# A change to a kernel

A Trainium2 kernel in raw Bass. Each change is traced through the code before it is run; then its result is given, and at the end why.

## The inputs

From the reference program:

~~~python
D_MODEL = 2048
BATCH = 1
SEQ = 256
DEPTH = 1
GRID_W = 64
CTX_LEN = 256
N_MIXERS = 3
N_LAYERS_A = (DEPTH + 2) // N_MIXERS
N_LAYERS_B = (DEPTH + 1) // N_MIXERS
N_LAYERS_C = DEPTH // N_MIXERS
NORM_EPS = 1e-6
ROPE_THETA = 10000.0
SSM_D_INNER = 2 * D_MODEL
SSM_HEAD_DIM = 64
SSM_HEADS = SSM_D_INNER // SSM_HEAD_DIM
SSM_STATE = 128
SSM_GROUPS = 8
SSM_CONV = 3
SSM_CHUNK = 128
SSM_CONV_DIM = SSM_D_INNER + 2 * SSM_GROUPS * SSM_STATE
SSM_IN_DIM = SSM_D_INNER + SSM_CONV_DIM + 2 * SSM_HEADS
HEAD_DIM = 128
WIN_HEADS = D_MODEL // HEAD_DIM
WIN_KV_HEADS = 4
WINDOW = 128
BLOCK = 128
DIFF_HEADS = D_MODEL // (2 * HEAD_DIM)
MOE_GROUPS = 4
MOE_EXPERTS_PER_GROUP = 8
MOE_EXPERTS = MOE_GROUPS * MOE_EXPERTS_PER_GROUP
MOE_TOP_K = 2
MOE_D_FF = D_MODEL // 4
MOE_BLOCK = 128
F32 = jnp.float32
kernel_name = "hybrid_ssd_swa_diffattn_hmoe_dit"
~~~

The reference program's inputs, by name, type and shape:

~~~text
x: float32 [1, 256, 2048]
c: float32 [1, 2048]
ctx: float32 [1, 256, 2048]
c_ctx: float32 [2048]
ada_w: float32 [1, 2048, 12288]
ada_b: float32 [1, 12288]
norm_g: float32 [1, 2, 2048]
ssm_w_in: float32 [1, 2048, 10368]
ssm_conv_w: float32 [1, 3, 6144]
ssm_conv_b: float32 [1, 6144]
ssm_a_log: float32 [1, 2, 64]
ssm_dt_bias: float32 [1, 2, 64]
ssm_d: float32 [1, 64]
ssm_norm_g: float32 [1, 4096]
ssm_w_out: float32 [1, 4096, 2048]
win_w_qkv: float32 [0, 2048, 3072]
win_q_g: float32 [0, 128]
win_k_g: float32 [0, 128]
win_sinks: float32 [0, 16]
win_w_out: float32 [0, 2048, 2048]
diff_w_qkv: float32 [0, 2048, 6144]
diff_q_g: float32 [0, 128]
diff_k_g: float32 [0, 128]
diff_lam: float32 [0, 4, 128]
diff_subln_g: float32 [0, 256]
diff_w_out: float32 [0, 2048, 2048]
moe_w_group: float32 [1, 2048, 4]
moe_b_group: float32 [1, 4]
moe_w_expert: float32 [1, 2048, 32]
moe_b_expert: float32 [1, 32]
moe_w_gate: float32 [1, 32, 2048, 512]
moe_w_up: float32 [1, 32, 2048, 512]
moe_w_down: float32 [1, 32, 512, 2048]
~~~

## The kernel

This version passes the check below. Parts that the changes do not touch are left out, as marked.

~~~python
from contextlib import ExitStack
import numpy as np
import concourse.bass as bass
from concourse import mybir
F32 = mybir.dt.float32
F32R = mybir.dt.float32r
I32 = mybir.dt.int32
U32 = mybir.dt.uint32
ALU = mybir.AluOpType
ACT = mybir.ActivationFunctionType
AX_X = mybir.AxisListType.X
P = 128
EPS = 1e-6
NEG = -1.0e30
CHUNKS = [("B", 0), ("C", 0), ("x", 0), ("z", 0), ("z", 1), ("x", 1), ("z", 2), ("z", 3), ("x", 2), ("x", 3)]
# ... lines 16 to 20 left out
NADA = 8
ADA_STEP = {0: 0, 1: 1, 2: 2, 3: 3, 5: 4, 6: 5, 7: 6, 8: 7}
LOADS = [("w", 0)] + [t for n in range(NCH - 1) for t in [("w", n + 1)] + ([("a", ADA_STEP[n])] if n in ADA_STEP else [])]
RAW = 3
SLOTS = 64
def build(nc, t):
    D = t["x"].shape[2]
    L = t["x"].shape[1]
    LC = t["ctx"].shape[1]
    T = L + LC
    KC = D // P
    TT = L // P
    DI = t["ssm_norm_g"].shape[1]
    IC = DI // P
    HEADS = t["ssm_d"].shape[1]
    CD = t["ssm_conv_w"].shape[2]
    GN = (CD - DI) // 2
    GROUPS = GN // P
    R = HEADS // GROUPS
    GC = IC // GROUPS
# ... lines 41 to 45 left out
    ADA1 = 2 * KC
    ADA2 = 4 * KC
# ... lines 48 to 52 left out
    DT_POS = 4 * NB1 // 2
# ... lines 54 to 57 left out
    HALF = R // 2
# ... lines 59 to 61 left out
    WC = 3 * P
# ... lines 63 to 71 left out
    def w_in_at(g, n):
        kind, c = CHUNKS[n]
        return {"z": Z0 + 512 * g + P * c, "x": X0 + 512 * g + P * c, "B": B0 + P * g, "C": C0 + P * g}[kind]
    def conv_col(g, n):
        kind, c = CHUNKS[n]
        return {"x": GC * g + c, "B": IC + g, "C": IC + GROUPS + g}[kind]
    with ExitStack() as ctx:
        def sb(name, shape, dt=F32):
            return ctx.enter_context(nc.sbuf_tensor(name, shape, dt))
        def sem(name):
            return ctx.enter_context(nc.semaphore(name))
        ident = sb("ident", [P, P])
        ones = sb("ones", [P, P])
# ... lines 85 to 88 left out
        packs = sb("packs", [P, 3, P])
        adab = packs[:, 0, 0:96]
        g0col, g1col = packs[:, 1, 96:112], packs[:, 1, 112:128]
        ngcol = packs[:, 2, 96:128]
        tapc = sb("tapc", [P, 4, 48])
        cvec = sb("cvec", [P, KC, 2])
# ... lines 95 to 97 left out
        sel = sb("sel", [P, 2])
        arow = sb("arow", [P, 512])
# ... lines 100 to 113 left out
        def at(name, kb, shape, dt=F32):
            size = int(np.prod(shape[1:])) * 4
            assert kb * KB + size <= ARENA, name
            return nc.alloc_sbuf_tensor_at(name, shape, dt, offset=base + int(kb * KB))
        hTh = at("hTh", 0, [P, KC, T], F32R)
        hTl = at("hTl", 32, [P, KC, T], F32R)
        raw = at("raw", 64, [P, RAW, D])
        whi = at("whi", 88, [P, 2, D], F32R)
        wlo = at("wlo", 104, [P, 2, D], F32R)
        xtok = at("xtok", 120, [P, 4, 512])
        xdtf = at("xdtf", 128, [P, TT, 512])
        xwf = at("xwf", 132, [P, TT, 512])
        bc = at("bc", 136, [P, R, L])
        ce = at("ce", 144, [P, R, L])
        wts = at("wts", 152, [P, R, WC])
        zs = at("zs", 164, [P, GC, L])
        dx = at("dx", 168, [P, GC, L])
        st = at("st", 172, [P, 2, 512])
# ... lines 132 to 136 left out
        th = at("th", 184, [P, 2, T])
        slx = at("slx", 188, [P, 2, T])
        cbm = at("cbm", 192, [P, 2, WC])
        ybuf = at("ybuf", 195, [P, 2, L])
        xrows = at("xrows", 120, [P, 4, D])
        xnT = at("xnT", 152, [P, KC, T])
        prow = at("prow", 184, [P, 3, P])
        sqr0 = at("sqr0", 186, [P, D])
        dtw = at("dtw", 120, [P, 8, T])
        a1rows = at("a1rows", 186, [P, 2, 512])
        cpad = at("cpad", 194, [P, KC, 32])
        drow = at("drow", 196, [P, HEADS])
        yraw = at("yraw", 0, [P, IC, L])
        yh = at("yh", 32, [P, IC, L], F32R)
# ... lines 151 to 157 stand in the diff
        shift_b = at("shift_b", 180, [P, D])
        x1 = at("x1", 0, [P, TT, D])
        h2 = at("h2", 16, [P, TT, D])
# ... lines 161 to 177 left out
        wt = [at(f"wt{j}", kb, [P, D]) for j, kb in enumerate((88, 96, 104, 112, 152, 160, 168, 176, 120, 128, 136, 144))]
# ... lines 179 to 184 left out
        slot = at("slot", 193.5, [P, P])
        itab = at("itab", 188, [1, 3 * P], I32)
        hdn = at("hdn", 190, [P, FC, SLOTS])
        blkdiag = at("blkdiag", 191, [P, 2, P])
        gtanh = at("gtanh", 191, [P, FC, SLOTS])
        gsil = at("gsil", 192, [P, FC, SLOTS])
# ... lines 191 to 199 stand in the diff
        s_const = sem("s_const")
        s_raw = [sem(f"s_raw{i}") for i in range(RAW)]
        s_ptr = sem("s_ptr")
# ... lines 203 to 210 left out
        s_ada = [sem(f"s_adaq{i}") for i in range(4)]
        s_bT = sem("s_bT")
        s_h = sem("s_h")
        s_hh = sem("s_hh")
        s_hl = sem("s_hl")
# ... lines 216 to 221 stand in the diff
        s_th = sem("s_th")
        s_prod = sem("s_prod")
        s_T = sem("s_T")
# ... lines 225 to 243 left out
        s_ebc = sem("s_ebc")
        s_wts = sem("s_wts")
        s_ce = sem("s_ce")
# ... lines 247 to 265 stand in the diff
        s_yt = sem("s_yt")
        s_yh = sem("s_yh")
        s_yl = sem("s_yl")
        s_a2 = sem("s_a2")
# ... lines 270 to 318 left out
        def a_view(slot):
            return raw[:, slot, :].rearrange("p (k n) -> p k n", k=4)
        def w_view(ring, slot):
            return ring[:, slot, :].rearrange("p (k n) -> p k n", k=KC)
        def raw_of(pos):
            return pos % RAW
        def raw_count(idx3, pos):
            return 16 * (idx3 + pos // RAW + 1)
        POS = {x: i for i, x in enumerate(LOADS)}
        def group_raw(g):
            return PRE // RAW + (len(LOADS) // RAW) * g
        @block.sync
        def _(sp):
            def front_load(pos):
                if pos == DT_POS:
                    src = w_in[:, :, DT0:DT0 + P]
                    sp.dma_start(w_view(raw, pos % RAW), src).then_inc(s_raw[pos % RAW], 16)
                    return
                a = pos - (pos > DT_POS)
                sp.dma_start(a_view(pos % RAW), ada_tile(A1_ORDER[a // 4], a % 4)).then_inc(s_raw[pos % RAW], 16)
            def front_free(pos):
                if pos == DT_POS:
                    sp.wait_ge(s_lo, 1)
                    return
                for i in range(4):
                    sp.wait_ge(s_ada[i], pos - (pos > DT_POS) + 1)
            for pos in range(PRE):
                if pos == RAW:
                    sp.dma_start(xrows[:, 0:2, :], t["x"][0].rearrange("(t p) d -> p t d", p=P)).then_inc(s_x, 16)
                    sp.dma_start(xrows[:, 2:4, :], t["ctx"][0].rearrange("(t p) d -> p t d", p=P)).then_inc(s_x, 16)
                if pos >= RAW:
                    front_free(pos - RAW)
                front_load(pos)
            def slot_free(g, pos, first):
                if pos >= RAW:
                    (kind, n), bg = LOADS[pos - RAW], g
                elif not first:
                    (kind, n), bg = LOADS[pos - RAW + len(LOADS)], g - 1
                else:
                    front_free(PRE - RAW + pos)
                    return
# ... lines 360 to 366 stand in the diff
                    if kind == "w" and CHUNKS[n] == ("z", 0):
                        src = w_in[:, :, bass.ds(g * 256 + g * 256, P)]
                    elif kind == "w":
                        src = w_in[:, :, bass.ds(w_in_at(g, n), P)]
                    else:
                        src = ada_tile(2 * g + (NB1 + n // 4), n % 4)
                    sp.dma_start(a_view(raw_of(pos)) if kind == "a" else w_view(raw, raw_of(pos)), src).then_inc(s_raw[raw_of(pos)], 16)
            group_loads(0, first=True)
            with sp.Fori(1, GROUPS) as g:
                group_loads(g)
            def y_load(g):
                for i in range(2):
# ... lines 379 to 386 stand in the diff
            for k in range(IC):
                if k < RAW:
                    bk, bn = LOADS[len(LOADS) - RAW + k]
# ... lines 390 to 396 stand in the diff
                if k == 2:
                    y_load(GROUPS - 1)
                    sp.wait_ge(s_fin2, IC)
# ... lines 400 to 403 left out
            sp.wait_ge(s_yl, IC)
            sp.wait_ge(s_yss, IC)
# ... lines 406 to 413 left out
            sp.wait_ge(s_wo, IC)
# ... lines 415 to 439 left out
            for q in range(4 * TT):
                nb, tt = q % 4, q // 4
                sp.wait_ge(s_acc2, nblk * (4 * TT) + (4 + q + 1))
                sp.dma_start(t["out"][0, tt * P:(tt + 1) * P, nb * 512:nb * 512 + 512], x1[:, tt, nb * 512:nb * 512 + 512]).then_inc(s_out[q % 2], 16)
# ... lines 444 to 446 left out
        def _(pool):
            pool.memset(ident[:, :], 0.0).then_inc(s_const, 1)
            pool.memset(ones[:, :], 1.0).then_inc(s_const, 1)
# ... lines 450 to 460 left out
            for i in range(2):
                rows = slice(HEADS * i, HEADS * (i + 1))
                pool.dma_start(cum_d[rows, :], dtw[rows, 6, 0:L]).then_inc(s_yst[i], 16)
# ... lines 464 to 470 left out
            def group_io(s):
# ... lines 472 to 474 left out
                for c in range(GC):
                    pool.wait_ge(s_fin2, GC * s + c + 1)
                    pool.dma_start(y_d[bass.ds(512 * s + P * c, P), :], ybuf[:, c % 2, :]).then_inc(s_yst[c % 2], 16)
# ... lines 478 to 487 left out
            pool.wait_ge(s_fin2, IC)
            for i, dst in enumerate((gate_b, shift_b, scale_b)):
                pool.dma_start(dst[:, :], mod_d[KC * i:KC * i + KC, :].rearrange("a b -> (a b)").partition_broadcast(P)).then_inc(s_modb, 16)
            for k in range(IC):
                if k % GC == 0:
                    pool.wait_ge(s_yld[k // GC], 16)
# ... lines 494 to 500 left out
            pool.wait_ge(s_wo, IC)
# ... lines 502 to 509 left out
        def _(act):
            ab = t["ada_b"][0].rearrange("(a b) -> a b", b=P)
            cw = t["ssm_conv_w"][0].rearrange("s (a b) -> (s a) b", b=P)
            col = lambda v: v.rearrange("(a b) -> a b", b=P)
            act.dma_start(prow[96:112, 0, :], col(t["c"][0])).then_inc(s_pack, 16)
            act.dma_start(prow[112:128, 0, :], col(t["c_ctx"])).then_inc(s_pack, 16)
            act.dma_start(prow[0:96, 0, :], ab).then_inc(s_pack, 16)
            act.dma_start(prow[0:96, 1, :], cw[0:96, :]).then_inc(s_pack, 16)
            act.dma_start(prow[96:112, 1, :], col(t["norm_g"][0, 0])).then_inc(s_pack, 16)
            act.dma_start(prow[112:128, 1, :], col(t["norm_g"][0, 1])).then_inc(s_pack, 16)
            act.dma_start(prow[0:48, 2, :], cw[96:144, :]).then_inc(s_pack, 16)
            act.dma_start(prow[48:96, 2, :], col(t["ssm_conv_b"][0])).then_inc(s_pack, 16)
            act.dma_start(prow[96:128, 2, :], col(t["ssm_norm_g"][0])).then_inc(s_pack, 16)
# ... lines 523 to 526 left out
            act.activation(cth[:, :, :], cvec[:, :, :], ACT.Tanh).then_inc(s_cvec, 1)
# ... lines 528 to 536 left out
            for tt in range(4):
                act.activation(xrows[:, tt, :], xrows[:, tt, :], ACT.Copy, scale=rstd[:, tt:tt + 1]).then_inc(s_xn, 1)
            def round_rows(j):
                for k in range(4 * j, 4 * j + 4):
                    act.wait_ge(s_h, 2 * k + 2)
                    act.activation(hTh[:, k, :], xnT[:, k, :], ACT.Copy).then_inc(s_hh, 1)
            def conv_hi(g, n):
                m = NCH * g + (n + 1)
# ... lines 545 to 551 stand in the diff
            act.activation(whi[:, 0, :], raw[:, DT_POS % RAW, :], ACT.Copy).then_inc(s_hi, 1)
            for j in range(1, len(BLOCK_PAIRS)):
                round_rows(j)
            conv_hi(0, 0)
# ... lines 556 to 565 left out
            act.activation(dtw[:, 7, 0:LC], dtw[:, 6, L:T], ACT.Exp, scale=-1.0, bias=tot[:, 0:1]).then_inc(s_dw, 1)
# ... lines 567 to 570 left out
            def turn_store(g, n):
                i = TURN_AT[n]
                act.wait_ge(s_T, NTURN * g + (i + 1))
                if n == 0:
                    act.activation(btok[:, :, :], TURN[:, 0:2 * P].rearrange("p (t n) -> p t n", t=2), ACT.Copy).then_inc(s_Tev, 1)
                else:
                    c = CHUNKS[n][1]
                    act.activation(xtok[:, :, P * c:P * c + P], TURN[:, :].rearrange("p (t n) -> p t n", t=4), ACT.Copy).then_inc(s_Tev, 1)
            def decays(s, hf):
                i = 2 * s + (hf + 1)
                act.wait_ge(s_seg, i)
# ... lines 582 to 588 stand in the diff
                for n in range(NCH):
                    if w and n in (4, 9):
                        ada_row(g, n // 9)
                    if w and n + 1 < NCH and not (isinstance(g, int) and g == 0 and n == 0):
                        conv_hi(g, n + 1)
                    if w and n + 1 == NCH:
                        if not (isinstance(g, int) and g == GROUPS - 1):
# ... lines 596 to 602 left out
                    if w and n in CONV_AT:
                        width = T if CHUNKS[n][0] in "Bx" else L
                        act.wait_ge(s_win, NCH * g + (n + 2))
# ... lines 606 to 609 left out
                        col = conv_col(g, n)
                        act.activation(cv[:, n % 2, 0:width], banks[(n + 1) % 2][:, 0:width], ACT.Identity,
                                       scale=tapc[:, 1, bass.ds(col, 1)], bias=tapc[:, 3, bass.ds(col, 1)]).then_inc(s_cvA, 1)
# ... lines 613 to 616 left out
                    if ssd and n == 2:
                        act.wait_ge(s_st, s + 1)
                        act.activation(st[:, 0, :], STK[0][:, :], ACT.Copy)
                        act.activation(st[:, 1, :], STK[1][:, :], ACT.Copy).then_inc(s_stev, 1)
# ... lines 621 to 630 stand in the diff
            steps(GROUPS - 1, True, True)
            steps(GROUPS, False, True)
            for k in range(IC):
                if k % GC == 0:
                    act.wait_ge(s_yld[k // GC], 16)
                act.activation(yh[:, k, :], yraw[:, k, :], ACT.Copy, scale=ngcol[:, k:k + 1]).then_inc(s_yh, 1)
                m = M_OUT + k
                act.wait_ge(s_raw[(OUT0 + k) % RAW], 16 * ((OUT0 + k) // RAW + 1))
                if k >= 2:
                    act.wait_ge(s_wo, k - 1)
                act.activation(whi[:, m % 2, :], raw[:, (OUT0 + k) % RAW, :], ACT.Copy).then_inc(s_hi, 1)
# ... lines 642 to 649 left out
            for k in range(1, KC, 2):
                act.wait_ge(s_h2t, k + 1)
                act.activation(h2T[:, k, :], banks[k % 2][:, 0:L], ACT.Copy).then_inc(s_h2tA, 1)
            for tt in range(TT):
                act.activation(h2h[:, tt, :], h2[:, tt, :], ACT.Copy).then_inc(s_h2h, 1)
# ... lines 655 to 661 left out
            for k in range(1, KC, 2):
                act.wait_ge(s_xg, k + 1)
                act.activation(xgT[:, k, 0:ROWS], banks[4 + k % 4][:, :], ACT.Copy).then_inc(s_xgA, 1)
            act.wait_ge(s_tab, 1)
            nblk = act.value_load(itab[0:1, 2 * P:2 * P + 1], min_val=2, max_val=P)
            def expert(b):
                for h in range(2):
                    act.wait_ge(s_gu[h], b * NQ + NQ)
                act.activation(gsb[:, :], banks[0][:, :], ACT.Copy).then_inc(s_gc, 1)
# ... lines 671 to 677 left out
        def _(dve):
            chained = [0]
            def ch(ins):
                chained[0] += 1
                ins.then_inc(s_v, 1)
                dve.wait_ge(s_v, chained[0])
# ... lines 684 to 692 left out
            dve.tensor_copy(cpad[:, :, 0:2], cvec[:, :, :]).then_inc(s_cvec, 1)
            dve.tensor_reduce(sel[:, :], ident[:, :].rearrange("p (i s) -> p s i", s=32)[:, 0:2, :], AX_X, ALU.add).then_inc(s_cvec, 1)
# ... lines 695 to 701 left out
            def ada_rows(n):
                blk = A1_ORDER[n]
                for i in range(4):
                    dve.wait_ge(s_ada[i], 4 * n + 4)
# ... lines 706 to 724 left out
            def rest(k):
                dve.wait_ge(s_hh, k + 1)
                dve.tensor_tensor(hTl[:, k, :], xnT[:, k, :], hTh[:, k, :].bitcast(F32), ALU.subtract).then_inc(s_hl, 1)
# ... lines 728 to 733 left out
            def lo(m, slot, raw_tile, free=True):
                dve.wait_ge(s_hi, m + 1)
                if free:
                    dve.wait_ge(s_win, m - 1)
                dve.tensor_tensor(wlo[:, slot, :], raw_tile, whi[:, slot, :].bitcast(F32), ALU.subtract).then_inc(s_lo, 1)
            def conv_lo(g, n):
                lo(NCH * g + (n + 1), (n + 1) % 2, raw[:, raw_of(POS[("w", n)]), :],
                   free=not (isinstance(g, int) and g == 0 and n == 0))
            ada_rows(2)
            ada_rows(3)
            lo(0, 0, raw[:, DT_POS % RAW, :], free=False)
            modulated(1)
            for j in range(2, len(BLOCK_PAIRS)):
# ... lines 747 to 752 stand in the diff
            dve.wait_ge(s_win, 1)
            dve.wait_ge(s_pack, 16 * SMALL)
            dve.tensor_scalar(dtw[:, X, :], banks[0][:, :], dtb[:, 0:1], None, ALU.add).then_inc(s_dtx, 1)
# ... lines 756 to 776 left out
            dve.tensor_tensor(dtw[:, WX, 0:LC], dtw[:, WX, 0:LC], dtw[:, SP_, L:T], ALU.mult).then_inc(s_dec, 1)
# ... lines 778 to 781 left out
            def store(g, n):
                kind, c = CHUNKS[n]
# ... lines 784 to 790 left out
                else:
# ... lines 792 to 794 left out
                    dst, w = slx[:, n % 2, :], T
                dve.scalar_tensor_tensor(dst, th[:, n % 2, 0:w], 1.0, cv[:, n % 2, 0:w], ALU.add, ALU.mult).then_inc(s_prod, 1)
                if kind == "B":
                    if not (isinstance(g, int) and g == 0):
# ... lines 799 to 801 left out
            def skip_term(g, n):
                c = CHUNKS[n][1]
                dve.wait_ge(s_prod, NCH * g + (n + 1))
                dve.tensor_scalar(dx[:, c, :], slx[:, n % 2, 0:L], dcol[:, bass.ds(GC * g + c, 1)], None, ALU.mult).then_inc(s_dx, 1)
            def differences(s, hf):
# ... lines 807 to 813 stand in the diff
                        j0, j1 = (tokg[:, 2 + j, d, HALF * hf + r:HALF * hf + r + 1] for j in range(2))
                        if d == 0:
                            a, b = (0, 2 * P, 0, L), (2 * P, WC, P, L)
                        else:
                            a, b = (0, P, 0, P), (P, WC, 0, L)
                        for (o0, o1, i0, i1), cj in ((a, j0), (b, j1)):
                            last = dve.tensor_scalar(wts[:, q, o0:o1], bc[:, q, i0:i1], cj, 0.0, ALU.subtract, ALU.min)
                last.then_inc(s_seg, 1)
            def weights(s, hf):
# ... lines 823 to 831 left out
                dve.tensor_tensor(ce[:, :, :], ce[:, :, :], cT2[:, :].unsqueeze(1).broadcast_to([P, R, L]), ALU.mult).then_inc(s_ce, 1)
            def scaled_x(s):
# ... lines 834 to 837 left out
                def heads(v):
                    return v.rearrange("p t (r e) -> p t r e", r=R)
                lat, con = heads(xtok[:, 0:2, :]), heads(xtok[:, 2:4, :])
                dve.tensor_tensor(heads(xdtf[:, :, :]), lat, by(0, 0), ALU.mult)
                dve.tensor_tensor(heads(xwf[:, :, :]), con, by(4, 0), ALU.mult)
# ... lines 843 to 849 stand in the diff
                dve.wait_ge(s_fin1, GC * s + (c + 1))
                dve.tensor_tensor(ybuf[:, c % 2, :], ybuf[:, c % 2, :], zs[:, c, :], ALU.mult).then_inc(s_fin2, 1)
            def masked(g):
# ... lines 853 to 856 left out
                dve.tensor_tensor(cbm[:, 0, 2 * P:WC], c1[:, P:L], tri_up[:, :], ALU.mult)
                dve.tensor_tensor(cbm[:, 1, 0:P], c0[:, 0:P], tri_lo[:, :], ALU.mult)
                dve.tensor_copy(cbm[:, 1, P:2 * P], c1[:, 0:P])
                dve.tensor_tensor(cbm[:, 1, 2 * P:WC], c1[:, P:L], tri_lo[:, :], ALU.mult).then_inc(s_cbm, 1)
            def drain(g, n):
                kind = CHUNKS[n][0]
                slot, bank = n % 2, banks[(n + 1) % 2]
                if kind == "z":
                    dve.wait_ge(s_win, NCH * g + (n + 2))
                    dve.tensor_scalar(cv[:, slot, 0:L], bank[:, 0:L], 0.5, None, ALU.mult).then_inc(s_drain, 1)
# ... lines 867 to 870 left out
                col = conv_col(g, n)
# ... lines 872 to 878 left out
            def steps(g, w, ssd):
                s = g - 1
                for n in range(NCH):
# ... lines 882 to 885 left out
                    if ssd and n == 0:
                        dve.tensor_copy(tokg[:, :, :, :], tokm[:, :, :, bass.ds(R * s, R)]).then_inc(s_tg, 1)
# ... lines 888 to 907 left out
                    if w and n == 7:
                        skip_term(g, 5)
                    if ssd and n in (1, 5):
# ... lines 911 to 937 stand in the diff
            with dve.Fori(1, GROUPS - 1) as g:
# ... lines 939 to 949 stand in the diff
                dve.wait_ge(s_yh, k + 1)
                dve.scalar_tensor_tensor(yl[:, k, :], yraw[:, k, :], ngcol[:, k:k + 1], yh[:, k, :].bitcast(F32),
                                         ALU.mult, ALU.subtract).then_inc(s_yl, 1)
                m = M_OUT + k
                dve.wait_ge(s_hi, m + 1)
                if k >= 2:
                    dve.wait_ge(s_wo, k - 1)
                dve.tensor_tensor(wlo[:, m % 2, :], raw[:, (OUT0 + k) % RAW, :], whi[:, m % 2, :].bitcast(F32),
                                  ALU.subtract).then_inc(s_lo, 1)
            dve.wait_ge(s_wo, IC)
            dve.wait_ge(s_modb, 48)
            dve.wait_ge(s_yss, IC)
            for q in range(8):
                tt, nb = q // 4, slice(q % 4 * 512, q % 4 * 512 + 512)
                dve.tensor_tensor(h2[:, tt, nb], banks[q][:, :], gate_b[:, nb], ALU.mult).then_inc(s_x1a, 1)
# ... lines 965 to 972 left out
            for q in range(8):
                tt, nb = q // 4, slice(q % 4 * 512, q % 4 * 512 + 512)
# ... lines 975 to 1069 left out
            def rows_of(start):
                dve.tensor_copy(xe[:, :, :], xgT[:, :, bass.ds(start, SLOTS)]).then_inc(s_xe, 1)
# ... lines 1072 to 1076 left out
            dve.tensor_scalar(blkdiag[:, 1, :], ident[:, :], rs[:, COL, 4:5], None, ALU.mult).then_inc(s_diag, 1)
# ... lines 1078 to 1087 left out
            def add_rows(b, tt):
                for nb in range(4):
                    cols = slice(512 * nb, 512 * nb + 512)
                    dve.wait_ge(s_cm[nb % 2], b * (2 * TT) + (2 * tt + nb // 2 + 1))
                    dve.tensor_tensor(x1[:, tt, cols], x1[:, tt, cols], banks[(1, 3, 6, 7)[nb]][:, :], ALU.add).then_inc(s_acc2, 1)
            def expert(b):
                both = banks[2][:, :].rearrange("p (f h n) -> p f h n", f=FC, h=2)
                first = isinstance(b, int)
# ... lines 1096 to 1119 left out
            dve.sem_inc(s_acc2, 12)
# ... lines 1121 to 1126 left out
        def _(pe):
# ... lines 1128 to 1132 left out
            def ada_block(n):
                if n >= 2:
                    pe.wait_ge(s_a1e, n - 1)
                for q in range(4):
                    a = 4 * n + q
                    pos = a + (a >= DT_POS)
                    pe.wait_ge(s_raw[pos % RAW], 16 * (pos // RAW + 1))
                    for i in range(4):
                        k = 4 * q + i
                        pe.matmul(banks[5 + n % 2][32 * i:32 * i + 32, :], cpad[:, k, :], a_view(pos % RAW)[:, i, :],
                                  start=(q == 0), stop=(q == 3), tile_position=(0, 32 * i)).then_inc(s_ada[i], 1)
            def ada_turn(n):
                blk = A1_ORDER[n]
                pe.wait_ge(s_a1e, n + 1)
                for j in range(4):
                    a = 4 * blk + j
                    last = pe.matmul(ADAK[:, 2 * a:2 * a + 2], a1rows[:, n % 2, P * j:P * j + P], sel[:, :], start=True, stop=True)
                last.then_inc(s_a1T, 1)
            def dt_part(j):
                wh, wl = w_view(whi, 0), w_view(wlo, 0)
                pe.wait_ge(s_lo, 1)
                for k in range(4 * j, 4 * j + 4):
                    pe.wait_ge(s_hl, k + 1)
                    pe.matmul(banks[0][:, :], wh[:, k, :], hTh[:, k, :], start=(k == 0), stop=False)
                    pe.matmul(banks[0][:, :], wh[:, k, :], hTl[:, k, :], start=False, stop=False)
# ... lines 1158 to 1163 stand in the diff
            for k in range(KC):
                if k >= 2:
                    pe.wait_ge(s_xte, k - 1)
                for tt in range(4):
                    if k == 0:
                        pe.wait_ge(s_xn, tt + 1)
                    last = pe.transpose(banks[k % 2][:, P * tt:P * tt + P], xrows[:, tt, P * k:P * k + P], ident[:, :])
# ... lines 1171 to 1174 left out
            for j in range(1, len(BLOCK_PAIRS)):
                for n in (2 * j, 2 * j + 1):
                    ada_block(n)
# ... lines 1178 to 1188 stand in the diff
                pe.wait_ge(s_dec, 1)
                for i, (q, a) in enumerate(((4, 0), (4, P), (6, 0), (6, P))):
                    pe.transpose(banks[3][:, P * i:P * i + P], dtw[:, q, a:a + P], ident[:, :])
                for i in range(2):
                    last = pe.transpose(banks[4][:, P * i:P * i + P], dtw[:, 7, P * i:P * i + P], ident[:, :])
                last.then_inc(s_dtT, 1)
                pe.wait_ge(s_tokm, 1)
            def turn(g, n):
                i = NTURN * g + TURN_AT[n]
                pe.wait_ge(s_prod, NCH * g + (n + 1))
                if not (isinstance(g, int) and g == 0 and n == 0):
# ... lines 1200 to 1207 left out
            def states(s):
                pe.wait_ge(s_xd, s + 1)
                pe.wait_ge(s_cbm, s + 1)
                for d in range(2):
                    for j in range(2):
                        rhs = xwf[:, j, :] if d == 0 else xtok[:, 2 + j, :]
                        last = pe.matmul(STK[d][:, :], btok[:, j, :], rhs, start=(j == 0), stop=(j == 1))
                last.then_inc(s_st, 1)
            def y_chunk(s, c):
                hf = c // 2
                pe.wait_ge(s_wts, 2 * s + (hf + 1))
                pe.wait_ge(s_ce, 2 * s + (hf + 1))
# ... lines 1220 to 1238 stand in the diff
                if not (isinstance(g, int) and g == 0):
                    pe.wait_ge(s_stev, g)
# ... lines 1241 to 1260 stand in the diff
                        turn(s, (8, 9)[n])
                    if ssd and n == 2:
                        states(s)
                    if w and n in (2, 4, 7):
                        turn(g, {2: 0, 4: 2, 7: 5}[n])
                    if ssd and n in (3, 6):
                        y_chunk(s, 0 if n == 3 else 2)
# ... lines 1268 to 1300 stand in the diff
            for tt in range(TT):
                last = pe.matmul(banks[0][:, tt:tt + 1], ysq[:, 1, P * tt:P * tt + P], ones[:, 0:1], start=True, stop=True)
            last.then_inc(s_yt, 1)
            pe.wait_ge(s_h2, TT)
            for k in range(KC):
                if k >= 2:
                    pe.wait_ge(s_h2tV if k % 2 == 0 else s_h2tA, k // 2)
                for tt in range(TT):
                    last = pe.transpose(banks[k % 2][:, P * tt:P * tt + P], h2[:, tt, P * k:P * k + P], ident[:, :])
# ... lines 1310 to 1339 left out
            def combine(b, tt):
                pe.wait_ge(s_gTb, b * 2)
                pe.wait_ge(s_osb, b * 2)
                for nb in range(4):
                    rows = slice(SLOTS * (nb % 2), SLOTS * (nb % 2) + SLOTS)
                    pe.wait_ge(s_acc2, b * (4 * TT) + (4 * tt + nb + 1))
                    pe.matmul(banks[(1, 3, 6, 7)[nb]][:, :], gTb[rows, P * tt:P * tt + P], osb[rows, nb // 2, :],
                              start=True, stop=True).then_inc(s_cm[nb % 2], 1)
            def expert(b):
                first = isinstance(b, int)
# ... lines 1350 to 1360 left out
                if first:
# ... lines 1362 to 1364 left out
                    pe.matmul(banks[6][:, 0:2 * P], ones[:, :], blkdiag[:, :, :].rearrange("p i n -> p (i n)"), start=True, stop=True).then_inc(s_tbl, 1)
# ... lines 1366 to 1384 left out
            for h in range(2):
                pe.sem_inc(s_cm[h], 2 * TT)
# ... lines 1387 to 1410 left out
~~~

## The check

Each version is built for the chip and then run in the instruction-level simulator with its race detector on. The run must end, and the outputs must be finite and agree with the reference within bounds. A version can fail by a data race, a semaphore race, a deadlock, NaN or inf, wrong values, a read of memory that it has not written, or a refusal by the build. The simulator fills memory that was never written with NaN and refuses most reads of bytes that still belong to an earlier tile.

## Change 1, to the kernel above

~~~diff
--- before.py
+++ after.py
@@ -151,7 +151,6 @@
         yl = at("yl", 120, [P, IC, L], F32R)
         ysq = at("ysq", 152, [P, 2, L])
         a2row = at("a2row", 154, [ADA2, P])
-        ada2 = at("ada2", 157, [P, ADA2])
         a2c = at("a2c", 156, [P, ADA2])
         gate_b = at("gate_b", 164, [P, D])
         scale_b = at("scale_b", 172, [P, D])
@@ -191,9 +190,9 @@
         banks = [ctx.enter_context(nc.psum_tensor(f"bank{i}", [P, 512], F32)) for i in range(8)]
         TURN, CBK, STK = banks[3], banks[4], [banks[5], banks[4]]
         ADAK = banks[2]
+        ADAC = banks[6][:, L:L + 16]
         cum_d = nc.dram_tensor("cum_d", (P, L), F32, kind="Internal").ap()
         y_d = nc.dram_tensor("y_d", (DI, L), F32, kind="Internal").ap()
-        mod2_d = nc.dram_tensor("mod2_d", (ADA2 // 4, 512), F32, kind="Internal").ap()
         mod_d = nc.dram_tensor("mod_d", (ADA2, P), F32, kind="Internal").ap()
         s_pack = sem("s_pack")
         s_x = sem("s_x")
@@ -216,6 +215,7 @@
         s_hi = sem("s_hi")
         s_lo = sem("s_lo")
         s_win = sem("s_win")
+        s_wh = sem("s_wh")
         s_drain = sem("s_drain")
         s_cvA = sem("s_cvA")
         s_cvB = sem("s_cvB")
@@ -247,19 +247,16 @@
         s_xd = sem("s_xd")
         s_st = sem("s_st")
         s_stev = sem("s_stev")
-        s_y = sem("s_y")
+        s_y = [sem(f"s_y{h}") for h in range(2)]
         s_fin1 = sem("s_fin1")
         s_fin2 = sem("s_fin2")
         s_yst = [sem(f"s_yst{i}") for i in range(2)]
         s_a1e = sem("s_a1e")
         s_a1T = sem("s_a1T")
-        s_acc = sem("s_acc")
-        s_ada2 = sem("s_ada2")
+        s_azero = sem("s_azero")
         s_asum = sem("s_asum")
         s_adaev = sem("s_adaev")
         s_ads = sem("s_ads")
-        s_a2in = sem("s_a2in")
-        s_a2p = sem("s_a2p")
         s_yld = [sem(f"s_yld{i}") for i in range(GROUPS)]
         s_ysq = sem("s_ysq")
         s_yss = sem("s_yss")
@@ -360,7 +357,8 @@
                 if kind == "w":
                     sp.wait_ge(s_lo, NCH * bg + (n + 2))
                 else:
-                    sp.wait_ge(s_ada2, NADA * bg + (n + 1))
+                    for i in range(4):
+                        sp.wait_ge(s_ada[i], NADA * bg + (ADA1 + n + 1))
             def group_loads(g, first=False):
                 for pos, (kind, n) in enumerate(LOADS):
                     slot_free(g, pos, first)
@@ -379,8 +377,6 @@
                     sp.wait_ge(s_yst[i], 16 * 2 * (g + 1) + 16)
                 sp.dma_start(yraw[:, GC * g:GC * g + GC, :],
                              y_d[512 * g:512 * g + 512, :].rearrange("(c p) t -> p c t", p=P)).then_inc(s_yld[g], 16)
-            sp.wait_ge(s_ads, 16 * 2 * GROUPS)
-            sp.dma_start(arow[0:ADA2, 0:P], mod2_d.rearrange("a (b p) -> (a b) p", p=P)).then_inc(s_a2in, 16)
             sp.wait_ge(s_win, M_OUT)
             for g in range(GROUPS - 1):
                 y_load(g)
@@ -390,7 +386,8 @@
                     if bk == "w":
                         sp.wait_ge(s_lo, NCH * (GROUPS - 1) + bn + 2)
                     else:
-                        sp.wait_ge(s_ada2, NADA * (GROUPS - 1) + bn + 1)
+                        for i in range(4):
+                            sp.wait_ge(s_ada[i], NADA * (GROUPS - 1) + ADA1 + bn + 1)
                 else:
                     sp.wait_ge(s_lo, M_OUT + k - RAW + 1)
                 sp.dma_start(raw[:, (OUT0 + k) % RAW, :], w_out[k]).then_inc(s_raw[(OUT0 + k) % RAW], 16)
@@ -545,7 +542,7 @@
                 pos = POS[("w", n)]
                 act.wait_ge(s_raw[raw_of(pos)], raw_count(group_raw(g), pos))
                 if not (isinstance(g, int) and g == 0 and n == 0):
-                    act.wait_ge(s_win, m - 1)
+                    act.wait_ge(s_wh, m - 1)
                 act.activation(whi[:, (n + 1) % 2, :], raw[:, raw_of(pos), :], ACT.Copy).then_inc(s_hi, 1)
             round_rows(0)
             act.wait_ge(s_raw[DT_POS % RAW], 16 * (DT_POS // RAW + 1))
@@ -582,7 +579,8 @@
                 act.activation(wts[:, :, :], wts[:, :, :], ACT.Exp).then_inc(s_expw, 1)
                 act.wait_ge(s_bc, 32 * i)
                 if hf == 1:
-                    act.wait_ge(s_y, GC * s + 2)
+                    for h in range(2):
+                        act.wait_ge(s_y[h], GC * s + 2)
                 act.activation(ce[:, :, :], bc[:, :, :], ACT.Exp).then_inc(s_ebc, 1)
             def steps(g, w, ssd):
                 s = g - 1
@@ -621,10 +619,11 @@
                     if w and n in (2, 4, 7):
                         turn_store(g, {2: 0, 4: 2, 7: 5}[n])
             def ada_row(g, j):
-                act.wait_ge(s_asum, 2 * g + (j + 1))
-                act.activation(arow[0:1, :], ADAK[0:1, :], ACT.Copy).then_inc(s_adaev, 1)
-                act.wait_ge(s_adaev, 2 * g + (j + 1))
-                act.dma_start(mod2_d[bass.ds(2 * g + j, 1), :], arow[0:1, :]).then_inc(s_ads, 16)
+                for i in range(4):
+                    act.wait_ge(s_ada[i], NADA * g + (ADA1 + 4 * j + 4))
+                if not (isinstance(g, int) and g == 0 and j == 0):
+                    act.wait_ge(s_asum, 2 * g + j)
+                act.activation(arow[:, :], ADAK[:, :], ACT.Copy).then_inc(s_adaev, 1)
             steps(0, True, False)
             with act.Fori(1, GROUPS - 1) as g:
                 steps(g, True, True)
@@ -747,6 +746,7 @@
                 ada_rows(2 * j)
                 ada_rows(2 * j + 1)
                 modulated(j)
+            dve.memset(ADAK[:, :], 0.0).then_inc(s_azero, 1)
             conv_lo(0, 0)
             conv_lo(0, 1)
             X, E, U, LN, SP_, LA, CUM, WX = range(8)
@@ -807,7 +807,8 @@
                 i = 2 * s + (hf + 1)
                 dve.wait_ge(s_bc, 32 * i)
                 if hf == 1:
-                    dve.wait_ge(s_y, GC * s + 2)
+                    for h in range(2):
+                        dve.wait_ge(s_y[h], GC * s + 2)
                 for d in range(2):
                     for r in range(HALF):
                         q = d * HALF + r
@@ -843,7 +844,8 @@
                 dve.tensor_tensor(lat, lat, by(0, 1), ALU.mult)
                 dve.tensor_tensor(con, con, by(4, 1), ALU.mult).then_inc(s_xd, 1)
             def finish(s, c):
-                dve.wait_ge(s_y, GC * s + (c + 1))
+                for h in range(2):
+                    dve.wait_ge(s_y[h], GC * s + (c + 1))
                 dve.wait_ge(s_dx, GC * s + (c + 1))
                 dve.wait_ge(s_yst[c % 2], 32 * s + (16 * (c // 2) + 16))
                 dve.tensor_tensor(ybuf[:, c % 2, :], banks[6 + c % 2][:, 0:L], dx[:, c, :], ALU.add).then_inc(s_fin1, 1)
@@ -911,27 +913,16 @@
                         weights(s, n // 5)
                     if w and n == 8:
                         masked(g)
-                    if w and n in ADA_STEP:
-                        ada_tile_sum(g, ADA_STEP[n])
                     if w:
                         drain(g, n)
+                    if w and n in (6, 9):
+                        ada_columns(g, n // 9)
                     if ssd and n == 1:
                         scaled_x(s)
-            def ada_tile_sum(g, n):
-                pos = POS[("a", n)]
-                dve.wait_ge(s_raw[raw_of(pos)], raw_count(group_raw(g), pos))
-                if n % 4 == 0 and not (isinstance(g, int) and g == 0 and n == 0):
-                    dve.wait_ge(s_ads, 32 * g + 4 * n)
-                for i in range(4):
-                    rows, ck = a_view(raw_of(pos))[:, i, :], cvec[:, 4 * (n % 4) + i, 0:1]
-                    if n % 4 == 0 and i == 0:
-                        last = dve.tensor_scalar(arow[:, :], rows, ck, None, ALU.mult)
-                    else:
-                        dve.wait_ge(s_acc, 32 * g + (4 * n + i))
-                        last = dve.scalar_tensor_tensor(arow[:, :], rows, ck, arow[:, :], ALU.mult, ALU.add)
-                    last.then_inc(s_acc, 1)
-                dve.wait_ge(s_acc, 32 * g + (4 * n + 4))
-                dve.sem_inc(s_ada2, 1)
+            def ada_columns(g, j):
+                dve.wait_ge(s_asum, 2 * g + (j + 1))
+                col = packs[:, 0, bass.ds(GROUPS * g + (ADA1 + 4 * j), 4)]
+                dve.tensor_tensor(col, ADAC[:, 8 * j:8 * j + 8:2], col, ALU.add).then_inc(s_ads, 1)
             dve.wait_ge(s_tokm, 1)
             dve.wait_ge(s_const, 6)
             steps(0, True, False)
@@ -939,11 +930,10 @@
                 steps(g, True, True)
             steps(GROUPS - 1, True, True)
             steps(GROUPS, False, True)
-            dve.wait_ge(s_a2p, 1)
-            ch(dve.tensor_tensor(ada2[:, :], banks[3][:, 256:256 + ADA2], adab[:, ADA1:ADA1 + ADA2], ALU.add))
-            dve.tensor_copy(a2c[:, :], ada2[:, :]).then_inc(s_a2, 1)
+            dve.wait_ge(s_ads, 2 * GROUPS)
+            dve.tensor_copy(a2c[:, :], adab[:, ADA1:ADA1 + ADA2]).then_inc(s_a2, 1)
             dve.wait_ge(s_a2, 1)
-            dve.scalar_tensor_tensor(a2c[:, 2 * KC:3 * KC], ada2[:, 2 * KC:3 * KC], 1.0, g1col, ALU.add, ALU.mult).then_inc(s_a2, 1)
+            dve.scalar_tensor_tensor(a2c[:, 2 * KC:3 * KC], a2c[:, 2 * KC:3 * KC], 1.0, g1col, ALU.add, ALU.mult).then_inc(s_a2, 1)
             dve.wait_ge(s_a2T, 1)
             dve.tensor_copy(a2row[:, :], banks[3][0:ADA2, 0:P]).then_inc(s_a2r, 1)
             for k in range(IC):
@@ -1158,6 +1148,7 @@
                     last = pe.matmul(banks[0][:, :], wl[:, k, :], hTh[:, k, :], start=False, stop=(k == KC - 1))
                 if j == len(BLOCK_PAIRS) - 1:
                     last.then_inc(s_win, 1)
+                    pe.sem_inc(s_wh, 1)
             pe.wait_ge(s_cvec, 4)
             ada_block(0)
             ada_turn(0)
@@ -1178,11 +1169,14 @@
                     ada_turn(n)
                 dt_part(j - 1)
             dt_part(len(BLOCK_PAIRS) - 1)
-            def project(bank, slot, width, inc):
+            def project(bank, slot, width, inc, m):
                 wh, wl = w_view(whi, slot), w_view(wlo, slot)
                 for k in range(KC):
                     pe.matmul(bank[:, 0:width], wh[:, k, :], hTh[:, k, 0:width], start=(k == 0), stop=False)
-                    pe.matmul(bank[:, 0:width], wh[:, k, :], hTl[:, k, 0:width], start=False, stop=False)
+                    last = pe.matmul(bank[:, 0:width], wh[:, k, :], hTl[:, k, 0:width], start=False, stop=False)
+                last.then_inc(s_wh, 1)
+                pe.wait_ge(s_lo, m + 1)
+                for k in range(KC):
                     last = pe.matmul(bank[:, 0:width], wl[:, k, :], hTh[:, k, 0:width], start=False, stop=(k == KC - 1))
                 last.then_inc(inc, 1)
             def dt_turn():
@@ -1220,19 +1214,21 @@
                 pe.wait_ge(s_stev, s + 1)
                 if c >= 2:
                     pe.wait_ge(s_fin1, GC * s + (c - 1))
-                for r in (2 * c, 2 * c + 1):
-                    o = banks[6 + c % 2][64 * (r % 2):64 * (r % 2) + 64, 0:L]
-                    hs = slice(64 * r, 64 * r + 64)
-                    for d in range(2):
-                        q = d * HALF + r % HALF
-                        pe.matmul(o, st[:, d, hs], ce[:, q, :], start=(d == 0), stop=False)
-                        if d == 0:
-                            pe.matmul(o, xdtf[:, 0, hs], wts[:, q, 0:2 * P], start=False, stop=False)
-                            pe.matmul(o[:, P:L], xdtf[:, 1, hs], wts[:, q, 2 * P:WC], start=False, stop=False)
-                        else:
-                            pe.matmul(o[:, 0:P], xtok[:, 0, hs], wts[:, q, 0:P], start=False, stop=False)
-                            last = pe.matmul(o, xtok[:, 1, hs], wts[:, q, P:WC], start=False, stop=True)
-                last.then_inc(s_y, 1)
+                heads = []
+                for h in range(2):
+                    r = 2 * c + h
+                    heads.append((banks[6 + c % 2][64 * h:64 * h + 64, 0:L], slice(64 * r, 64 * r + 64), r % HALF))
+                for d in range(2):
+                    for o, hs, r in heads:
+                        pe.matmul(o, st[:, d, hs], ce[:, d * HALF + r, :], start=(d == 0), stop=False)
+                for o, hs, r in heads:
+                    pe.matmul(o, xdtf[:, 0, hs], wts[:, r, 0:2 * P], start=False, stop=False)
+                for o, hs, r in heads:
+                    pe.matmul(o[:, P:L], xdtf[:, 1, hs], wts[:, r, 2 * P:WC], start=False, stop=False)
+                for o, hs, r in heads:
+                    pe.matmul(o[:, 0:P], xtok[:, 0, hs], wts[:, HALF + r, 0:P], start=False, stop=False)
+                for h, (o, hs, r) in enumerate(heads):
+                    pe.matmul(o, xtok[:, 1, hs], wts[:, HALF + r, P:WC], start=False, stop=True).then_inc(s_y[h], 1)
             def c_times_b(g):
                 pe.wait_ge(s_bT, g + 1)
                 pe.wait_ge(s_prod, NCH * g + 2)
@@ -1241,20 +1237,37 @@
                 for j in range(2):
                     last = pe.matmul(CBK[:, L * j:L * j + L], bT[:, P * j:P * j + P], cT[:, :], start=True, stop=True)
                 last.then_inc(s_cb, 1)
+            def ada_tile_sum(g, j):
+                pos = POS[("a", j)]
+                pe.wait_ge(s_raw[raw_of(pos)], raw_count(group_raw(g), pos))
+                if j % 4 == 0:
+                    if isinstance(g, int) and g == 0 and j == 0:
+                        pe.wait_ge(s_azero, 1)
+                    else:
+                        pe.wait_ge(s_adaev, 2 * g + j // 4)
+                for i in range(4):
+                    pe.matmul(ADAK[32 * i:32 * i + 2, :], cvec[:, 4 * (j % 4) + i, :], a_view(raw_of(pos))[:, i, :],
+                              start=(j % 4 == 0), stop=(j % 4 == 3), tile_position=(0, 32 * i)).then_inc(s_ada[i], 1)
+            def ada_columns(g, j):
+                pe.wait_ge(s_adaev, 2 * g + (j + 1))
+                if not (isinstance(g, int) and g == 0):
+                    pe.wait_ge(s_ads, 2 * g + (j - 1))
+                for i in range(4):
+                    last = pe.matmul(ADAC[:, 8 * j + 2 * i:8 * j + 2 * i + 2], arow[:, P * i:P * i + P], sel[:, :], start=True, stop=True)
+                last.then_inc(s_asum, 1)
             def steps(g, w, ssd):
                 s = g - 1
                 for n in range(NCH):
                     if w:
                         m = NCH * g + (n + 1)
                         pe.wait_ge(s_hi, m + 1)
-                        pe.wait_ge(s_lo, m + 1)
                         if isinstance(g, int) and g == 0 and n == 0:
                             pass
                         elif isinstance(g, int) and g == 0 and n == 1:
                             pe.wait_ge(s_dtx, 1)
                         else:
                             pe.wait_ge(s_drain, NCH * g + (n - 1))
-                        project(banks[(n + 1) % 2], (n + 1) % 2, T if CHUNKS[n][0] in "Bx" else L, s_win)
+                        project(banks[(n + 1) % 2], (n + 1) % 2, T if CHUNKS[n][0] in "Bx" else L, s_win, m)
                         if isinstance(g, int) and g == 0 and n == 1:
                             dt_turn()
                     if ssd and n in (0, 1):
@@ -1268,33 +1281,33 @@
                         y_chunk(s, 1 if n == 3 else 3)
                     if w and n == 7:
                         c_times_b(g)
-                    if w and n in (3, 8):
-                        pe.wait_ge(s_acc, 32 * g + (16 if n == 3 else 32))
-                        pe.matmul(ADAK[0:1, :], ones[:, 0:1], arow[:, :], start=True, stop=True).then_inc(s_asum, 1)
+                    if w and n in ADA_STEP:
+                        ada_tile_sum(g, ADA_STEP[n])
+                    if w and n in (5, 9):
+                        ada_columns(g, n // 9)
             steps(0, True, False)
             with pe.Fori(1, GROUPS - 1) as g:
                 steps(g, True, True)
             steps(GROUPS - 1, True, True)
             steps(GROUPS, False, True)
-            pe.wait_ge(s_a2in, 16)
             pe.wait_ge(s_Tev, NTURN * GROUPS)
-            pe.transpose(banks[3][:, 256:256 + ADA2], arow[0:ADA2, 0:P], ident[0:ADA2, 0:ADA2]).then_inc(s_a2p, 1)
             pe.wait_ge(s_a2, 2)
             pe.transpose(banks[3][0:ADA2, 0:P], a2c[:, :], ident[:, :]).then_inc(s_a2T, 1)
-            pe.wait_ge(s_adaev, 2 * GROUPS)
             pe.wait_ge(s_stev, GROUPS)
             pe.wait_ge(s_a2r, 1)
             pe.wait_ge(s_fin1, IC)
             for k in range(IC):
                 m = M_OUT + k
-                pe.wait_ge(s_yl, k + 1)
-                pe.wait_ge(s_lo, m + 1)
-                for tt in range(TT):
-                    ys_, yls = yh[:, k, P * tt:P * tt + P], yl[:, k, P * tt:P * tt + P]
-                    for a, ring, first, final in ((ys_, whi, True, False), (ys_, wlo, False, False), (yls, whi, False, True)):
+                for ys_, seen, ring in ((yh, s_yh, whi), (yl, s_yl, whi), (yh, s_lo, wlo)):
+                    if ring is wlo:
+                        pe.wait_ge(s_lo, m + 1)
+                    else:
+                        pe.wait_ge(seen, k + 1)
+                        pe.wait_ge(s_hi, m + 1)
+                    for tt in range(TT):
                         for nb in range(4):
-                            last = pe.matmul(banks[4 * tt + nb][:, :], a, ring[:, m % 2, 512 * nb:512 * nb + 512],
-                                             start=(k == 0 and first), stop=(k == IC - 1 and final))
+                            last = pe.matmul(banks[4 * tt + nb][:, :], ys_[:, k, P * tt:P * tt + P], ring[:, m % 2, 512 * nb:512 * nb + 512],
+                                             start=(k == 0 and ys_ is yh and ring is whi), stop=(k == IC - 1 and ring is wlo))
                 last.then_inc(s_wo, 1)
             pe.wait_ge(s_yss, IC)
             pe.wait_ge(s_x1a, 1)
~~~

### Trace

1. Hunks in order.
- `ada2` at 157 KiB is removed.
- `ADAC = banks[6][:, L:L + 16]` is added and `mod2_d` removed.
- `s_wh` is added.
- `s_y` becomes a pair, `s_azero` is new, and `s_acc`, `s_ada2`, `s_a2in`, `s_a2p` go.
- SP frees ada slots by `s_ada[i]`, and the `mod2_d` reload is removed.
- ACT `conv_hi` waits on `s_wh` instead of `s_win`.
- ACT and DVE wait on both `s_y[h]`.
- `ada_row` copies all of bank 2 into `arow`.
- DVE zeroes ADAK, and its `ada_columns` adds ADAC (bank 6) into `packs`.
- The tail builds `a2c` from `adab`.
- PE gains `pe.sem_inc(s_wh, 1)`, a split `project`, a reordered `y_chunk`, `ada_tile_sum` and `ada_columns`, and a reordered output projection.

2. SP counts. The front runs 8 blocks of 4 tiles, each adding 1 to every `s_ada[i]`, giving 32 = ADA1 = 2*KC. Group tile n then makes it 8g + 32 + n + 1. For g=0, n=0 the wait is 33, for g=7, n=7 it is 96, and the last PE increment reaches 96. These agree.

3. Ada values. PE writes rows 32i and 32i+1 of bank 2 with `cvec` [128, 2] at column tile 32i. The other rows come from `dve.memset(ADAK...)`, and PE waits `s_azero`. `sel` sums rows 32i+s. ADAC columns 8j+2i hold the latent part, and the step-2 slice takes four of them. The destination is 8g + 32 + 4j, while the tile block is 2g + NB1 + j, or column 4(2g+8+j), with NB1 = 8 following from ADA1 = 32. The two are equal. One VectorE input is in PSUM and one in SBUF, which is legal.

4. Reuse of bank 2 and `arow`. `ada_tile_sum(g, 4)` waits `s_adaev` 2g+1, which follows the ACT read for j=0, and tile 0 of the next group waits 2(g+1). `ada_row(g, 1)` waits `s_asum` 2g+1, so the column matmuls have read `arow`. Ordered on both sides.

5. Could the new waits deadlock? ACT at n=4 needs tile 3, which PE makes at n=3. ACT at n=9 needs tile 7, which PE makes at n=8 from load position 17; that load waits on position 14 (w8). PE columns run at n=5 and n=9, and DVE reads them at n=6 and n=9 after its drains. No cycle appears.

6. May ACT overwrite `whi` before DVE's `lo` two chunks back has read it? `s_wh` m-1 covers only the PE reads. The positions are w0 0, w1 1, w2 3, w3 5, w4 7, w5 9, w6 10, w7 12, w8 14, w9 16. Loading w2 requires position 0 free, hence lo of w0. Loading w6 (10) requires w4 (7). The next group's w1 (19) requires w9 (16). ACT waits `s_raw`, so the DMA chain orders every steady-state trip.

7. The first trip is different. `dt_part` ends with `last.then_inc(s_win, 1)` and then a separate `pe.sem_inc(s_wh, 1)`. ACT's `conv_hi(0, 1)` has m=2, writes `whi[:, 0, :]` and waits `s_wh` 1. The dt matmuls read `w_view(whi, 0)`. Is the increment a completion signal? The Trainium skill's page on PSUM says that a semaphore operation run by the sequencer waits only for dispatch of prior engine instructions, not their completion. Raw position 1 is held by earlier front work through `front_free`, which names no dt matmul completion. ACT lines 556 to 565 are left out, so another wait could sit there; on the printed lines the overwrite is not ordered behind the last dt reads.

8. `y_chunk`. The heads use partitions 0-63 and 64-127, different quadrants, so each start clears only its own bits. Each head keeps its start first and its stop last. Each final matmul increments its own `s_y[h]`, and the readers wait on both. This closes.

9. Bank 6. ADAC is columns 256-271 over all 128 partitions, and `y_chunk(s, 0)` and `y_chunk(s, 2)` write columns 0-255 of the same bank. The bytes are disjoint, but the PSUM page says engines collide per bank and quadrant, whatever the columns.

10. Trace g=1, n=6. PE runs `project`, raising `s_win` to 18, and goes straight to `y_chunk(0, 2)`. Its waits are `s_wts` 2, `s_ce` 2, `s_stev` 1 and `s_fin1` 1. None is `s_ads`. DVE at n=6 runs `drain(1, 6)`, a z chunk waiting `s_win` 10+8 = 18, and then `ada_columns(1, 0)`, which waits `s_asum` 3 (raised by PE at n=5) and reads `ADAC[:, 0:8:2]`.

11. Does an earlier wait hold `y_chunk(0, 2)` back until that read? DVE's `weights(0, 1)` runs at n=5, ahead of drain 6, so `s_ce` does not. `s_fin1` 1 is `finish(0, 0)`, which cannot be placed after this read by any printed line. The new read has as its only later guard `pe.wait_ge(s_ads, 2 * g + (j - 1))`, reached at PE's next ADAC write, long after chunk 2. The DVE read falls one short drain after `s_win`, exactly while PE streams sixteen fp32-output matmuls for chunks 2 and 3, half of them into bank 6. In a middle group g=4 the same holds with `s_win` 48 and `s_asum` 9.

12. The reverse direction: PE's ADAC write at n=5 has no `s_fin1` wait against `finish(s, 0)` reading bank 6. The place of `finish` in the DVE order is left out, so this stays open.

13. Tail. `s_ads` 16 is 2 per group over 8 groups, so all of `adab` is ready before `a2c` is copied. The in-place scale follows `s_a2` 1. In the output projection, `s_wo` rises once per k after three passes; start is only yh with whi at k=0, and stop falls on the wlo pass. `yh`, `yl`, `whi` and `wlo` each have a wait. Bank 6 is free of ADAC readers because PE waits `s_a2` 2, which follows `s_ads`. Sound.

14. Weighing. The values come out right on paper and nothing hangs. Two faults remain, both unordered accesses: the dt `whi` slot overwritten behind a sequencer-only increment (met first, in the front), and VectorE reading bank 6 while TensorE writes it from g=1, n=6 onward. The second rests wholly on printed lines. The forecast is a data race or PSUM bank conflict.

Verdict before the run: it fails with a data race (chance of passing: 14 in 100).

### Result

The version failed with a data race.

~~~text
RaceCondition: Single-core race (core 0)
WRITE(whi_52) without proper synchronization with prior op READ(whi_52) which is PE instruction #253, but this WRITE is only synchronized with PE instructions through #251.
Prior Instruction I-3826 :  PE Matmult out=[dt.float32@bank0_set:[[512, 128], [1, 512]]] in=[dt.float32r@hTl_50_set+4096:[[8192, 128], [1, 512]], dt.float32r@whi_52_set+1024:[[4096, 128], [1, 128]]] start_tensor_calc=False stop_tensor_calc=False tile_size=(128, 128) tile_position=(0, 0) 
Current Instruction I-1133 : ACT Activation wait:S[s_wh]>=1 out=[dt.float32r@whi_52_set:[[4096, 128], [1, 2048]]] in=[dt.float32@raw_51_set+2048:[[6144, 128], [1, 2048]], 0, 1, 0] func=ActivationFunctionType.Copy  update:S[s_hi]++1
~~~

## Trying a fix

Step 7 found this. ACT I-1133 waits `s_wh` >= 1 and overwrites `whi` slot 0; PE #253 is a dt matmul at k = 8 (`whi`+1024, `hTl`+4096), beyond the ordered #251. `s_wh` must rise on completion of the last dt matmul reading `whi`.

~~~diff
--- before.py
+++ after.py
@@ -1145,9 +1145,10 @@
                     pe.wait_ge(s_hl, k + 1)
                     pe.matmul(banks[0][:, :], wh[:, k, :], hTh[:, k, :], start=(k == 0), stop=False)
-                    pe.matmul(banks[0][:, :], wh[:, k, :], hTl[:, k, :], start=False, stop=False)
+                    high = pe.matmul(banks[0][:, :], wh[:, k, :], hTl[:, k, :], start=False, stop=False)
+                    if k == KC - 1:
+                        high.then_inc(s_wh, 1)
                     last = pe.matmul(banks[0][:, :], wl[:, k, :], hTh[:, k, :], start=False, stop=(k == KC - 1))
                 if j == len(BLOCK_PAIRS) - 1:
                     last.then_inc(s_win, 1)
-                    pe.sem_inc(s_wh, 1)
             pe.wait_ge(s_cvec, 4)
             ada_block(0)
~~~

The increment now rides on the k = 15 matmul with `hTl`, the last dt read of `whi`; matmuls complete in order, so all earlier reads are covered. The total of `s_wh` stays one before `project`, so no later count moves. DVE's read of that slot precedes through `s_lo` 1. The first race may have hidden another: bank 6, shared by `ADAC` and `y_chunk` at disjoint columns, stays as it was. Passing is somewhat more likely than not. Chance of passing: 66 in 100.

The patched version failed with a data race.

~~~text
PsumBankConflict: PSUM bank conflict (core 0): PE WRITE(bank6) and the earlier DVE READ(bank6) both use PSUM bank 6, partitions 0-31, and nothing orders them: the earlier instruction is DVE instruction #209 and engine PE is only synchronized with DVE instructions through #208. Two engines may not access one 2048-byte PSUM bank within the same 32-partition quadrant at the same time, reads included and whether or not their bytes overlap (here partitions 0-127 on DVE and 0-127 on PE): the bank is one single-ported RAM per partition and the hardware does not arbitrate. On trn2 the NEFF runs to completion and NRT reports TRAINIUM_NC_ERROR_TYPE_PSUM_COLLISION (NRT_EXEC_COMPLETED_WITH_ERR, code 1004), a colliding read can return corrupted data and a colliding Activation or DVE write is mostly dropped; measured for every pairing of a PE write, an Activation read or write and a DVE read or write in one block, clean across quadrants and across banks. Order the two with a semaphore wait, or put them on different banks. (neuron-cc's scheduler fences such pairs, in a pass concourse does not run; 
~~~

### A second try, on top of the first

The first fault is gone and another that it hid shows: bank 6. PE writes partitions 0-127, which only the `ADAC` matmuls do there; `y_chunk` writes halves. DVE #209, one past #208, is likely `finish(0, 0)`: PE's `ada_columns` waits `s_adaev` and `s_ads`, never `s_fin1`, at n=5. `ADAC = banks[6][:, L:L + 16]` set this off. The reverse pair, DVE reading `ADAC` while `y_chunk(s, 2)` writes, is open too. Waits for both depend on left-out places of `finish` and might deadlock. `STK[0]`, bank 5, serves instead: `y_chunk(s, 0)` waits `s_stev` s+1 before n=5, and `states` waits `s_xd`, raised by `scaled_x`, after DVE's previous `ADAC` reads. In group 0, `s_azero` follows the front's reads of bank 5.

~~~diff
--- before.py
+++ after.py
@@ -191,5 +191,5 @@
         TURN, CBK, STK = banks[3], banks[4], [banks[5], banks[4]]
         ADAK = banks[2]
-        ADAC = banks[6][:, L:L + 16]
+        ADAC = banks[5][:, L:L + 16]
         cum_d = nc.dram_tensor("cum_d", (P, L), F32, kind="Internal").ap()
         y_d = nc.dram_tensor("y_d", (DI, L), F32, kind="Internal").ap()
~~~

Bank 6 returns to `y_chunk` and `finish` alone. In bank 5, each `ADAC` half is written and read between two `states` calls; the second write follows the first read through `s_drain` in group 0 and `s_ads` later. The tail waits `s_a2` and `s_stev` before reusing the bank. No count or space changes. What remains is a left-out user of bank 5 or a further hidden race, so passing is likely but not sure. Chance of passing: 80 in 100.

The patched version passed the check.

The passing run confirms that both reported faults are cured, though it was not run on a chip; the first run did not clear bank 6. That #209 is `finish(0, 0)` and that `s_azero` follows the front's bank 5 reads are guesses at left-out lines. "which only the `ADAC` matmuls do there" and "`y_chunk` and `finish` alone" hold within the groups: the output projection also writes bank 6. "`s_ads` later" is false: at j=1 it covers earlier groups; `s_drain` orders every group.

## Why change 1 failed

The deciding rule is in the Trainium skill's PSUM page: a sequencer-only increment waits for dispatch of earlier engine work, not its completion. Before the change, ACT waited on `s_win`, attached to the last dt matmul itself.

The second fault has its own rule, from the same page: two engines may not use one bank in the same quadrant at once, even at disjoint columns. Before the change the column sums of the ada rows did not touch bank 6, and `s_fin1` ordered PE's later chunks there behind `finish`.

On a chip the early increment could let ACT overwrite weights that PE has yet to read, so the harm is real; no chip was run.

The trace in hindsight. The forecast was right. Step 7 decided it, and the message confirms its gap despite left-out ACT lines.

Step 11 is false in "sixteen fp32-output matmuls for chunks 2 and 3": each chunk issues 4 + 8 = 12, so 24, with 12 into bank 6. It is also false in "reached at PE's next ADAC write": that write, g=1, j=1, waits `s_ads` 2, already met by group 0. The first `s_ads` wait covering the third increment is at g=2, j=0. Its "only later guard" is false too: before g=1, n=9 PE waits `s_drain` 18, which `drain(1, 7)` raises after the `ADAC` read. That wait still comes after `y_chunk(0, 2)`.

The first try's run reported a bank 6 conflict with a DVE read before a PE write over all partitions. That is the direction of step 12, which left it open, and its DVE side is likely a `finish` read. The reverse pair of step 11 was not reported. The patched version has neither, since `ADAC` moves to bank 5.

Step 14 is false in "rests wholly on printed lines": `y_chunk(0, 2)` waits `s_fin1` 1, and the place of `finish(0, 0)` in the DVE order is left out, so that wait could order the `ADAC` read.

To carry over. When a wait is moved from an increment attached to a matmul to a new semaphore, check that every increment of the new one follows the completion of the last matmul reading the buffer. It may sit on that matmul, on a later one or on a drain, but not on a standalone `sem_inc` with neither a PE wait that covers that matmul nor a drain before it. When a new tile takes spare columns of a PSUM bank, check every other engine's use of that bank in the same quadrants, whatever the columns, in both directions.
